# Transformer block: two gated FFNs, window attention with sinks, retention, norms

A Trainium2 kernel in raw Bass, and a series of changes to it. Each change is traced through the code, then its result is given.

The kernel runs 256 tokens of width 2048 through a half-step gated FFN, a mixing layer of window attention with sinks beside four-head retention, a second FFN and a final norm. SP streams weights into `raw`; ACT rounds each half tile into `w_hi`, DVE subtracts to get `w_lo`, and PE forms each weight product from three matmuls accumulated in the eight banks of `ps`. Halves are numbered `8 * g + k` and counted by `hi_ready`, `lo_ready` and `half_used`, with ACT and DVE running `LEAD` (4) halves in front of PE. During the twelve 448-column blocks of the input projection PE interleaves four attention quads, for which Pool stages `q_in`, `kT` and `v`. Ordering between engines is by hand-written semaphore waits, some of them on semaphores that start with a credit from `sem_inc`.

## The inputs

The reference program's inputs, by name, type and shape:

~~~text
x: float32 [1, 256, 2048]
norm_ffn1_w: float32 [1, 2048]
ffn1_w_gate: float32 [1, 2048, 5632]
ffn1_w_up: float32 [1, 2048, 5632]
ffn1_w_down: float32 [1, 5632, 2048]
norm_mix_w: float32 [1, 2048]
w_in: float32 [1, 2048, 5376]
attn_sinks: float32 [1, 16]
ret_gn_w: float32 [1, 1024]
w_out: float32 [1, 2048, 2048]
norm_ffn2_w: float32 [1, 2048]
ffn2_w_gate: float32 [1, 2048, 5632]
ffn2_w_up: float32 [1, 2048, 5632]
ffn2_w_down: float32 [1, 5632, 2048]
norm_final_w: float32 [2048]
~~~

## The kernel

This version passes the check below. Parts that the changes do not touch are left out, as marked.

~~~python
from contextlib import ExitStack
import numpy as np
import concourse.bass as bass
from concourse import mybir
P = 128
D = 2048
SEQ = 256
T = SEQ // P
KT = D // P
F = 5632
W = 512
NF = F // W
ND = D // W
D_IN = 5376
WI = 448
NI = D_IN // WI
CH = 64
HD = 64
KV = 2
QUAD = 4
NQ = 16 // QUAD
RH = 4
RD = 256
A_K, A_V, R_Q, R_V, R_G = 1024, 1152, 1280, 3328, 4352
EPS = 1e-6
RAW = 4
LEAD = 4
HALF = 2 * W
G_FFN = [0, 3 * NF + NI + 4]
G_IN = 3 * NF
G_OUT = G_IN + NI
HALVES = 8 * (G_FFN[1] + 3 * NF)
X_FFN = [2, 2 + 4 * NF + 8]
X_OUT = 2 + 4 * NF
FFN1, MIX, FFN2, FINAL = range(4)
ALU = mybir.AluOpType
ACT = mybir.ActivationFunctionType
AX = mybir.AxisListType
F32 = mybir.dt.float32
F32R = mybir.dt.float32r
BF16 = mybir.dt.bfloat16
def build(nc, x_d, norms_d, g1, u1, d1, w_in, sinks_d, gn_d, w_out, g2, u2, d2, fw_d, ident_d, cos_d, sin_d,
          decay_d, out_d):
    ffn_w = [(g1, u1, d1), (g2, u2, d2)]
    with ExitStack() as ctx:
        def sb(name, shape, dt=F32, stack=ctx):
            return stack.enter_context(nc.sbuf_tensor(name, shape, dt))
        def sem(name):
            return ctx.enter_context(nc.semaphore(name))
# ... lines 50 to 60 left out
        gn_w = sb("gn_w", [P, 8])
        sinks = sb("sinks", [P, NQ * T * QUAD])
        neg_sinks = sb("neg_sinks", [P, NQ * T * QUAD])
        cos = sb("cos", [P, T, RD // 2])
        sin = sb("sin", [P, T, RD // 2])
        decay = sb("decay", [P, RH, 3 * P])
        junk = sb("junk", [P, T, W], BF16)
        sq = sb("sq", [P, 4, T, ND])
        ms = sb("ms", [P, 4, T])
        ms_eps = sb("ms_eps", [P, 4, T])
        rstd = sb("rstd", [P, 4, T])
        minus_half = sb("minus_half", [P, T])
        with ExitStack() as ffn:
            sg = sb("sg", [P, T, W], F32, ffn)
            h = sb("h", [P, T, W], F32, ffn)
# ... lines 76 to 105 left out
        ps = ctx.enter_context(nc.psum_tensor("ps", [P, 8, W], F32))
        B_GATE, B_UP, B_DOWN = 0, 2, 4
# ... lines 108 to 117 left out
        xT_lo_ready = sem("xT_lo_ready")
        sq_ready = sem("sq_ready")
        ms_added = sem("ms_added")
        ms_ready = sem("ms_ready")
        rstd_ready = sem("rstd_ready")
        half_const = sem("half_const")
        silu_done = sem("silu_done")
# ... lines 125 to 127 left out
        hT_lo_ready = sem("hT_lo_ready")
        x_added = sem("x_added")
        proj_ready = sem("proj_ready")
        neg_sinks_ready = sem("neg_sinks_ready")
        k_turned = sem("k_turned")
        kT_ready = sem("kT_ready")
        kT_zeroed = sem("kT_zeroed")
        v_ready = sem("v_ready")
        q_in_ready = sem("q_in_ready")
        kT_in_ready = sem("kT_in_ready")
        v_in_ready = sem("v_in_ready")
        q_turned = sem("q_turned")
        qT_ready = sem("qT_ready")
        logits_ready = sem("logits_ready")
        soft = sem("soft")
        neg_m_ready = sem("neg_m_ready")
        sink_m_ready = sem("sink_m_ready")
        probs_ready = sem("probs_ready")
        sink_e_ready = sem("sink_e_ready")
        probs_turned = sem("probs_turned")
        probsT_a = sem("probsT_a")
        probsT_b = sem("probsT_b")
        pv_done = sem("pv_done")
        att_ready = sem("att_ready")
        att_turned = sem("att_turned")
        attT_hi_ready = sem("attT_hi_ready")
        attT_lo_ready = sem("attT_lo_ready")
        rot = sem("rot")
        gate_ready = sem("gate_ready")
# ... lines 157 to 174 left out
        def f32(ap):
            return ap.bitcast(F32)
        def rot_view(half, head):
            qk = proj[:, :, R_Q:R_V].rearrange("p t (q h d) -> p t q h d", q=2, h=RH)
            return qk[:, :, :, head, half * (RD // 2):(half + 1) * (RD // 2)]
        @block.sync
        def _(sp):
            def load(g, s, src, width=W):
                if not (isinstance(g, int) and g == 0):
                    sp.wait_ge(lo_ready, 8 * g + 2 * s - 6)
                dst = raw[:, s, :].rearrange("p (k c) -> p k c", k=4)[:, :, 0:width]
                sp.dma_start(dst, src).then_inc(raw_loaded[s], 16)
            def rows(w, r0, c0, width=W):
                return w[bass.ds(r0, 4 * P), bass.ds(c0, width)].rearrange("(k p) c -> p k c", p=P)
            def load_ffn_in(f, g, i):
                for part in range(2):
                    for s in range(4):
                        load(g + part, s, rows(ffn_w[f][part], 4 * P * s, i * W))
            def load_ffn_down(f, g, i):
                for s in range(4):
                    load(g, s, rows(ffn_w[f][2], i * W, s * W))
            def load_ffn(f):
                load_ffn_in(f, G_FFN[f], 0)
                if f == 1:
                    sp.wait_ge(retT_lo_ready, RH)
                    sp.dma_start(proj[:, 0, 0:D], fw_d.partition_broadcast(P)).then_inc(fw_loaded, 16)
                with sp.Fori(1, NF) as i:
                    g = 3 * i + (G_FFN[f] - 1)
                    load_ffn_in(f, g, i)
                    load_ffn_down(f, g + 2, i - 1)
                load_ffn_down(f, G_FFN[f] + 3 * NF - 1, NF - 1)
# ... lines 206 to 229 left out
        def _(pe):
            def half(g, k, a_hi, a_lo, kt, bank, first, last, width=W):
                pe.wait_ge(lo_ready, 8 * g + (k + 1))
                for j in range(2):
                    for t in range(T):
                        out = ps[:, bank + t, 0:width]
                        xh, xl = (a[:, kt + j, t * P:(t + 1) * P] for a in (a_hi, a_lo))
                        wh, wl = (w[:, k % LEAD, j, 0:width] for w in (w_hi, w_lo))
                        pe.matmul(out, xh, wh, start=first and j == 0, stop=False)
                        pe.matmul(out, xh, wl, start=False, stop=False)
                        mm = pe.matmul(out, xl, wh, start=False, stop=last and j == 1)
                mm.then_inc(half_used, 1)
            def turn(bank, col, src):
                return pe.transpose(ps[0:src.shape[1], bank, col:col + P], src, ident[:])
            def turn_x(norm, n):
                if norm == FFN1:
                    pe.wait_ge(x_loaded[n], 16)
                else:
                    pe.wait_ge(x_added, {MIX: X_FFN[0] + 4 * (NF - 1), FFN2: X_OUT + 4}[norm] + n + 1)
                bank = (B_GATE, B_UP, B_DOWN, B_UP)[n]
                if n == 3:
                    pe.wait_ge(xT_lo_ready, 4 * norm + 2)
                elif n == 0 and norm == MIX:
                    pe.wait_ge(silu_done, T * NF)
                elif n == 1 and norm == MIX:
                    pe.wait_ge(h_ready, T * NF)
                elif n == 0 and norm == FFN2:
                    pe.wait_ge(rkT_ready, RH)
                    pe.wait_ge(rqT_ready, RH)
                elif n == 1 and norm == FFN2:
                    pe.wait_ge(retT_lo_ready, RH)
                    pe.wait_ge(y_raw_ready, T * RH)
                for j in range(4):
                    for t in range(T):
                        kt = 4 * n + j
                        mm = turn(bank + j // 2, (j % 2) * SEQ + t * P, x[:, t, kt * P:(kt + 1) * P])
                mm.then_inc(xT_turned, 1)
            def wide(norm, g, bank, width=W):
                for k in range(8):
                    if norm is not None and k % 2 == 0:
                        pe.wait_ge(xT_lo_ready, 4 * norm + k // 2 + 1)
                    half(g, k, xT_hi, xT_lo, 2 * k, bank, k == 0, k == 7, width)
            def turn_h(f, i):
                c = 11 * f + i
                pe.wait_ge(h_ready, 2 * c + 2)
                pe.wait_ge(x_added, 4 * i + (X_FFN[f] - 1))
                for b in range(2):
                    for j in range(2):
                        for t in range(T):
                            mm = turn(B_DOWN + b, j * SEQ + t * P, h[:, t, (2 * b + j) * P:(2 * b + j + 1) * P])
                    mm.then_inc(hT_turned, 1)
            def down(f, g, i, tail=False):
                c = 11 * f + i
                pe.wait_ge(hT_lo_ready, 2 * c + 2)
                for n in range(ND):
                    if n > 0:
                        pe.wait_ge(x_added, 4 * i + (X_FFN[f] + n - 1))
                    for u in range(2):
                        half(g, 2 * n + u, hT_hi, hT_lo, 2 * u, B_DOWN + 2 * (n % 2), u == 0, u == 1)
                    if tail and f == 0 and n in (1, 2):
                        turn_x(MIX, n - 1)
                if tail and f == 0:
                    turn_x(MIX, 2)
                    turn_x(MIX, 3)
            def ffn(f):
                norm = (FFN1, FFN2)[f]
                wide(norm, G_FFN[f], B_GATE)
                wide(norm, G_FFN[f] + 1, B_UP)
                with pe.Fori(1, NF) as i:
                    g = 3 * i + (G_FFN[f] - 1)
                    turn_h(f, i - 1)
                    pe.wait_ge(silu_done, 2 * i + 22 * f)
                    wide(None, g, B_GATE)
                    pe.wait_ge(h_ready, 2 * i + 22 * f)
                    wide(None, g + 1, B_UP)
                    down(f, g + 2, i - 1)
                turn_h(f, NF - 1)
                down(f, G_FFN[f] + 3 * NF - 1, NF - 1, tail=True)
            def logits(quad):
                pe.wait_ge(kT_ready, 3)
                pe.wait_ge(qT_ready, quad)
                pe.wait_ge(kT_in_ready, quad)
                for t in range(T):
                    for hh in range(QUAD):
                        for c in range(2):
                            n = CH if t == 0 and c == 0 else 2 * CH
                            mm = pe.matmul(ps[c * CH:(c + 1) * CH, B_DOWN + 2 + t, hh * P:hh * P + n],
                                           qT[:, t, hh * P + c * CH:hh * P + (c + 1) * CH],
                                           kT[:, t, c, 0:n], start=True, stop=True)
                mm.then_inc(logits_ready, 1)
            def weigh(quad):
                pe.wait_ge(probsT_a, quad)
                pe.wait_ge(probsT_b, quad)
                pe.wait_ge(v_in_ready, quad)
                for t in range(T):
                    for hh in range(QUAD):
                        for c in range(2):
                            col = (t * QUAD + hh) * HD
                            mm = pe.matmul(ps[c * CH:(c + 1) * CH, B_DOWN + 2, col:col + HD],
                                           probsT[:, t, hh * P + c * CH:hh * P + (c + 1) * CH],
                                           v[:, t, c, :], start=True, stop=True)
                mm.then_inc(pv_done, 1)
            def in_projection():
                def pair(i, quad=None):
                    if quad is not None:
                        pe.wait_ge(kT_ready, 3)
                        pe.wait_ge(q_in_ready, quad)
                        for t in range(T):
                            for hh in range(QUAD):
                                mm = turn(B_DOWN + t, hh * P, q_in[:, t, hh * HD:(hh + 1) * HD])
                        mm.then_inc(q_turned, 1)
                    for e in range(2):
                        pe.wait_ge(proj_ready, 2 * i + (e + 1))
                        for k in range(8):
                            if quad is None and k % 2 == 0:
                                pe.wait_ge(xT_lo_ready, 4 * MIX + k // 2 + 1)
                            if quad is not None and (e, k) == (0, 1):
                                pe.wait_ge(attT_lo_ready, quad)
                            half(2 * i + (G_IN + e), k, xT_hi, xT_lo, 2 * k, B_GATE + 2 * e, k == 0, k == 7, WI)
                            if quad is not None and (e, k) == (0, 1):
                                logits(quad)
                            if quad is not None and (e, k) == (0, 6):
                                pe.wait_ge(probs_ready, quad)
                                for t in range(T):
                                    for hh in range(QUAD):
                                        mm = turn(B_DOWN + t, hh * P, probs[:, t, hh, :])
                                mm.then_inc(probs_turned, 1)
                            if quad is not None and (e, k) == (1, 1):
                                weigh(quad)
                            if quad is not None and (e, k) == (1, 4):
                                pe.wait_ge(att_ready, quad)
                                for k2 in range(2):
                                    for t in range(T):
                                        mm = turn(B_DOWN + 3, k2 * SEQ + t * P, att[:, t, k2 * P:(k2 + 1) * P])
                                mm.then_inc(att_turned, 1)
                with pe.Fori(0, 2) as i:
                    pair(i)
                pe.wait_ge(proj_ready, 2 + 3)
                for g in range(KV):
                    for t in range(T):
                        mm = turn(B_DOWN, (g * T + t) * P, proj[:, t, A_K + g * HD:A_K + (g + 1) * HD])
                mm.then_inc(k_turned, 1)
                pe.wait_ge(kT_ready, 3)
                with pe.Fori(1, NQ + 1) as quad:
                    pair(quad + 1, quad)
            def retention_start(hd):
                pe.wait_ge(rot, 6 * (hd + 1))
                pe.wait_ge(proj_ready, 2 + NI)
                if hd:
                    pe.wait_ge(rqT_ready, hd)
                    pe.wait_ge(rkT_ready, hd)
                for qk in range(2):
                    for dt in range(2):
                        for t in range(T):
                            c0 = R_Q + qk * RH * RD + hd * RD + dt * P
                            mm = turn(B_GATE + qk, dt * SEQ + t * P, proj[:, t, c0:c0 + P])
                mm.then_inc(rqk_turned, 1)
            def retention_scores(hd):
                pe.wait_ge(rqT_ready, hd + 1)
                pe.wait_ge(rkT_ready, hd + 1)
                if hd:
                    pe.wait_ge(retT_lo_ready, hd)
                for m in range(T):
                    for dt in range(2):
                        mm = pe.matmul(ps[:, B_UP, 2 * P * m:2 * P * m + SEQ - m * P], rkT[:, dt, m * P:(m + 1) * P],
                                       rqT[:, dt, m * P:SEQ], start=dt == 0, stop=dt == 1)
                mm.then_inc(scores_done, 1)
            def retention_out(hd):
                pe.wait_ge(scores_ready, hd + 1)
                if hd:
                    pe.wait_ge(y_raw_ready, T * hd)
                for t in range(T):
                    for m in range(t + 1):
                        c0 = 2 * P * m + (t - m) * P
                        mm = pe.matmul(ps[:, B_UP + 1, t * RD:(t + 1) * RD], scores[:, c0:c0 + P],
                                       proj[:, m, R_V + hd * RD:R_V + (hd + 1) * RD], start=m == 0, stop=m == t)
                mm.then_inc(ret_done, 1)
            def retention_turn(hd):
                pe.wait_ge(y_ready, hd + 1)
                for k2 in range(2):
                    for t in range(T):
                        mm = turn(B_UP, k2 * SEQ + t * P, y[:, t, k2 * P:(k2 + 1) * P])
                mm.then_inc(y_turned, 1)
            for n in range(ND):
                if n == 0:
                    pe.wait_ge(consts_loaded, 32)
                turn_x(FFN1, n)
            ffn(0)
            in_projection()
            pe.wait_ge(attT_lo_ready, 1 + NQ)
            for n in range(ND):
                retention_start(n)
                if n >= 2:
                    pe.wait_ge(x_added, X_OUT + n - 1)
                for k in range(4):
                    half(G_OUT, 4 * n + k, attT_hi, attT_lo, 2 * k, B_DOWN + 2 * (n % 2), k == 0, k == 3)
# ... lines 426 to 431 left out
            for n in range(ND):
                pe.wait_ge(x_added, X_OUT + 4 + n - 1)
                for k in range(4):
                    half(G_OUT + 2, 4 * n + k, xT_hi, xT_lo, 8 + 2 * k, B_DOWN + 2 * (n % 2), k == 0, k == 3)
                    if k == 1 and n in (1, 2):
                        turn_x(FFN2, n - 1)
            turn_x(FFN2, 2)
# ... lines 439 to 441 left out
        def _(act):
            def split(g, k, first=False):
                g, k = g + k // 8, k % 8
                s = k // 2
                if not first:
                    act.wait_ge(half_used, 8 * g + (k + 1 - LEAD))
                if k % 2 == 0:
                    act.wait_ge(raw_loaded[s], 16 * g + 16)
                dst = w_hi[:, k % LEAD, :, :].rearrange("p k c -> p (k c)")
                act.activation(dst, raw[:, s, (k % 2) * HALF:(k % 2 + 1) * HALF], ACT.Copy).then_inc(hi_ready, 1)
            def position(g, k):
                if not (isinstance(g, int) and 8 * g + k + LEAD >= HALVES):
                    split(g, k + LEAD)
            def xT(norm, n):
                act.wait_ge(xT_turned, 4 * norm + n + 1)
                bank = (B_GATE, B_UP, B_DOWN, B_UP)[n]
                for j in range(4):
                    kt = 4 * n + j
                    a = act.activation(xT_hi[:, kt, :], ps[:, bank + j // 2, (j % 2) * SEQ:(j % 2 + 1) * SEQ],
                                       ACT.Copy, scale=norms[:, norm, kt:kt + 1])
                a.then_inc(xT_hi_ready, 1)
            def squares(norm, n):
                if norm == FFN1:
                    act.wait_ge(x_loaded[n], 16)
                else:
                    act.wait_ge(x_added, {MIX: X_FFN[0] + 4 * (NF - 1), FFN2: X_OUT + 4,
                                          FINAL: X_FFN[1] + 4 * (NF - 1)}[norm] + n + 1)
                for t in range(T):
                    c = T * (4 * norm + n) + t
                    if c >= T:
                        act.wait_ge(sq_ready, c - T + 1)
                    act.activation(junk[:, t, :], x[:, t, n * W:(n + 1) * W], ACT.Square,
                                   accum_out=sq[:, norm, t, n:n + 1]).then_inc(sq_ready, 1)
            def silu(f, g, i):
                act.wait_ge(half_used, 8 * g + 8)
                for t in range(T):
                    if not (isinstance(i, int) and f == 0):
                        act.wait_ge(h_ready, 2 * i + (22 * f + t - 1))
                    act.activation(sg[:, t, :], ps[:, B_GATE + t, :], ACT.Silu,
                                   scale=rstd[:, (FFN1, FFN2)[f], t:t + 1]).then_inc(silu_done, 1)
            def hT(f, i):
                for b in range(2):
                    act.wait_ge(hT_turned, 2 * i + (22 * f + b + 1))
                    act.activation(hT_hi[:, 2 * b:2 * b + 2, :].rearrange("p k s -> p (k s)"), ps[:, B_DOWN + b, :],
                                   ACT.Copy).then_inc(hT_hi_ready, 1)
            def ffn(f):
                g0 = G_FFN[f]
                for k in range(16):
                    position(g0, k)
                    if k == 7:
                        act.wait_ge(rstd_ready, (FFN1, FFN2)[f] + 1)
                        silu(f, g0, 0)
                with act.Fori(1, NF) as i:
                    g = 3 * i + (g0 - 1)
                    for k in range(24):
                        position(g, k)
                        if k == 0:
                            hT(f, i - 1)
                        if k == 7:
                            silu(f, g, i)
                g = g0 + 3 * NF - 1
                hT(f, NF - 1)
                for k in range(8):
                    position(g, k)
                    if f == 0:
                        if k in (3, 5):
                            xT(MIX, (k - 3) // 2)
                            squares(MIX, (k - 3) // 2)
                        if k == 7:
                            for n in (2, 3):
                                xT(MIX, n)
                            for n in (2, 3):
                                squares(MIX, n)
                    elif k % 2:
                        squares(FINAL, k // 2)
            def proj_out(b, bank):
                act.wait_ge(half_used, 8 * b + (8 * G_IN + 8))
                for t in range(T):
                    a = act.activation(proj[:, t, bass.ds(b * WI, WI)], ps[:, bank + t, 0:WI], ACT.Copy,
                                       scale=rstd[:, MIX, t:t + 1])
                a.then_inc(proj_ready, 1)
            def in_pair(i, j=None):
                for k in range(16):
                    position(2 * i + G_IN, k)
                    if k == 7:
                        proj_out(2 * i, B_GATE)
                    if k == 15:
                        proj_out(2 * i + 1, B_UP)
                    if j is None:
                        continue
                    if k == 0:
                        act.wait_ge(q_turned, j + 1)
                        act.activation(qT.rearrange("p t c -> p (t c)"),
                                       ps[0:HD, B_DOWN:B_DOWN + 2, :].rearrange("p t c -> p (t c)"),
                                       ACT.Copy).then_inc(qT_ready, 1)
                    if k == 2:
                        act.wait_ge(neg_m_ready, j + 1)
                        for t in range(T):
                            for hh in range(QUAD):
                                c = t * QUAD + hh
                                a = act.activation(probs[:, t, hh, :], ps[:, B_DOWN + 2 + t, hh * P:(hh + 1) * P],
                                                   ACT.Exp, bias=neg_m[:, c:c + 1], scale=HD ** -0.5,
                                                   accum_out=den[:, c:c + 1])
                        a.then_inc(probs_ready, 1)
                        act.wait_ge(sink_m_ready, j + 1)
                        act.activation(sink_e[:], sink_m[:], ACT.Exp).then_inc(sink_e_ready, 1)
                    if k == 6:
                        act.wait_ge(probs_turned, j + 1)
                        act.activation(probsT[:, 0, :], ps[:, B_DOWN, :], ACT.Copy).then_inc(probsT_a, 1)
                    if k == 12:
                        act.wait_ge(att_turned, j + 1)
                        act.activation(attT_hi[:, bass.ds(2 * j, 2), :], ps[:, B_DOWN + 3, :].rearrange(
                            "p (k s) -> p k s", k=2), ACT.Copy).then_inc(attT_hi_ready, 1)
            act.wait_ge(consts_loaded, 32)
            for n in range(ND):
                xT(FFN1, n)
                squares(FFN1, n)
                split(0, n, first=True)
            ffn(0)
            act.sem_inc(proj_ready, 2)
            act.wait_ge(rstd_ready, MIX + 1)
            with act.Fori(0, 2) as i:
                in_pair(i)
            with act.Fori(0, NQ) as j:
                in_pair(j + 2, j)
            for n in range(ND):
                for k in range(4):
                    position(G_OUT, 4 * n + k)
                    if k == 0:
                        act.wait_ge(rqk_turned, n + 1)
                        act.activation(rqT.rearrange("p k s -> p (k s)"), ps[:, B_GATE, :],
                                       ACT.Copy).then_inc(rqT_ready, 1)
                        gate = proj[:, :, R_G + n * RD:R_G + (n + 1) * RD]
                        if n == 0:
                            act.wait_ge(proj_ready, 2 + NI)
                        act.activation(gate, gate, ACT.Silu).then_inc(gate_ready, 1)
                    if k == 2:
                        act.wait_ge(gn_ready, n + 1)
                        act.wait_ge(y_raw_ready, T * (n + 1))
                        if n:
                            act.wait_ge(y_turned, n)
# ... lines 583 to 603 left out
        def _(dve):
            def split(g, k):
                g, k = g + k // 8, k % 8
                dve.wait_ge(hi_ready, 8 * g + (k + 1))
                flat = "p k c -> p (k c)"
                dve.tensor_tensor(w_lo[:, k % LEAD, :, :].rearrange(flat),
                                  raw[:, k // 2, (k % 2) * HALF:(k % 2 + 1) * HALF],
                                  f32(w_hi[:, k % LEAD, :, :].rearrange(flat)), ALU.subtract).then_inc(lo_ready, 1)
            def position(g, k):
                if not (isinstance(g, int) and 8 * g + k + LEAD >= HALVES):
                    split(g, k + LEAD)
            def xT(norm, n):
                dve.wait_ge(xT_hi_ready, 4 * norm + n + 1)
                bank = (B_GATE, B_UP, B_DOWN, B_UP)[n]
                for j in range(4):
                    kt = 4 * n + j
                    a = dve.scalar_tensor_tensor(out=xT_lo[:, kt, :],
                                                 in0=ps[:, bank + j // 2, (j % 2) * SEQ:(j % 2 + 1) * SEQ],
                                                 scalar=norms[:, norm, kt:kt + 1], in1=f32(xT_hi[:, kt, :]),
                                                 op0=ALU.mult, op1=ALU.subtract)
                a.then_inc(xT_lo_ready, 1)
            def mean_square(norm):
                dve.wait_ge(sq_ready, T * (4 * norm + 4))
                dve.tensor_reduce(ms[:, norm, :], sq[:, norm, :, :], AX.X, ALU.add).then_inc(ms_added, 1)
                dve.wait_ge(ms_added, norm + 1)
                dve.tensor_scalar(ms_eps[:, norm, :], ms[:, norm, :], 1.0 / D, EPS, ALU.mult,
                                  ALU.add).then_inc(ms_ready, 1)
            def gated(f, g, i):
                dve.wait_ge(half_used, 8 * g + 16)
                for t in range(T):
                    dve.wait_ge(silu_done, 2 * i + (22 * f + t + 1))
                    if not (isinstance(i, int) and f == 0) and t == 0:
                        dve.wait_ge(hT_turned, 2 * i + 22 * f)
                    dve.scalar_tensor_tensor(out=h[:, t, :], in0=ps[:, B_UP + t, :],
                                             scalar=rstd[:, (FFN1, FFN2)[f], t:t + 1], in1=sg[:, t, :],
                                             op0=ALU.mult, op1=ALU.mult).then_inc(h_ready, 1)
            def hT(f, i):
                for b in range(2):
                    dve.wait_ge(hT_hi_ready, 2 * i + (22 * f + b + 1))
                    dve.tensor_tensor(hT_lo[:, 2 * b:2 * b + 2, :].rearrange("p k s -> p (k s)"),
                                      ps[:, B_DOWN + b, :],
                                      f32(hT_hi[:, 2 * b:2 * b + 2, :].rearrange("p k s -> p (k s)")),
                                      ALU.subtract).then_inc(hT_lo_ready, 1)
            def add(g, k, n, scale):
                dve.wait_ge(half_used, 8 * g + (k + 1))
                for t in range(T):
                    xb = x[:, t, n * W:(n + 1) * W]
                    a = dve.scalar_tensor_tensor(out=xb, in0=ps[:, B_DOWN + 2 * (n % 2) + t, :], scalar=scale,
                                                 in1=xb, op0=ALU.mult, op1=ALU.add)
                a.then_inc(x_added, 1)
            def ffn(f):
                g0 = G_FFN[f]
                for k in range(16):
                    position(g0, k)
                    if k == 15:
                        dve.wait_ge(rstd_ready, (FFN1, FFN2)[f] + 1)
                        gated(f, g0, 0)
                with dve.Fori(1, NF) as i:
                    g = 3 * i + (g0 - 1)
                    for k in range(24):
                        position(g, k)
                        if k == 0:
                            hT(f, i - 1)
                        if k == 15:
                            gated(f, g, i)
                        if k >= 16 and k % 2:
                            add(g, k, (k - 16) // 2, 0.5)
                g = g0 + 3 * NF - 1
                hT(f, NF - 1)
                for k in range(8):
                    position(g, k)
                    if k % 2:
                        add(g, k, k // 2, 0.5)
                    if f == 0 and k in (3, 5):
                        xT(MIX, (k - 3) // 2)
                    if f == 0 and k == 7:
                        xT(MIX, 2)
                        xT(MIX, 3)
                        mean_square(MIX)
            def in_pair(i, j=None):
                for k in range(16):
                    position(2 * i + G_IN, k)
                    if j is None:
                        continue
                    if k == 1:
                        dve.wait_ge(logits_ready, j + 1)
                        first = ps[0:CH, B_DOWN + 2, :].rearrange("p (h c) -> p h c", h=QUAD)
                        dve.memset(first[:, :, CH:2 * CH], -3.0e38).then_inc(soft, 1)
                        dve.wait_ge(soft, 4 * j + 1)
                        dve.tensor_reduce(lmax[:], ps[:, B_DOWN + 2:B_DOWN + 4, :].rearrange(
                            "p t (h c) -> p (t h) c", h=QUAD), AX.X, ALU.max).then_inc(soft, 1)
                        dve.wait_ge(soft, 4 * j + 2)
                        dve.scalar_tensor_tensor(out=neg_m[:], in0=lmax[:], scalar=-HD ** -0.5,
                                                 in1=neg_sinks[:, bass.ds(8 * j, 8)], op0=ALU.mult,
                                                 op1=ALU.min).then_inc(neg_m_ready, 1)
                        dve.wait_ge(neg_m_ready, j + 1)
                        dve.tensor_tensor(sink_m[:], sinks[:, bass.ds(8 * j, 8)], neg_m[:],
                                          ALU.add).then_inc(sink_m_ready, 1)
                    if k == 6:
                        dve.wait_ge(sink_e_ready, j + 1)
                        dve.tensor_tensor(den2[:], den[:], sink_e[:], ALU.add).then_inc(soft, 1)
                        dve.wait_ge(soft, 4 * j + 3)
                        dve.reciprocal(rden[:], den2[:]).then_inc(soft, 1)
                        dve.wait_ge(probs_turned, j + 1)
                        dve.tensor_copy(probsT[:, 1, :], ps[:, B_DOWN + 1, :]).then_inc(probsT_b, 1)
                    if k == 9:
                        dve.wait_ge(pv_done, j + 1)
                        dve.wait_ge(soft, 4 * j + 4)
                        dve.tensor_tensor(att[:].rearrange("p t (h d) -> p (t h) d", h=QUAD),
                                          ps[:, B_DOWN + 2, :].rearrange("p (h d) -> p h d", d=HD),
                                          rden[:].unsqueeze(2).to_broadcast([P, T * QUAD, HD]),
                                          ALU.mult).then_inc(att_ready, 1)
                    if k == 12:
                        dve.wait_ge(attT_hi_ready, j + 1)
                        dve.tensor_tensor(attT_lo[:, bass.ds(2 * j, 2), :],
                                          ps[:, B_DOWN + 3, :].rearrange("p (k s) -> p k s", k=2),
                                          f32(attT_hi[:, bass.ds(2 * j, 2), :]),
                                          ALU.subtract).then_inc(attT_lo_ready, 1)
            dve.sem_inc(x_added, X_FFN[0])
            dve.sem_inc(attT_lo_ready, 1)
            dve.wait_ge(mix_consts, 16 * 5)
            dve.tensor_scalar(neg_sinks[:], sinks[:], -1.0, None, ALU.mult).then_inc(neg_sinks_ready, 1)
            dve.wait_ge(consts_loaded, 32)
            for n in range(ND):
                xT(FFN1, n)
                split(0, n)
            mean_square(FFN1)
            ffn(0)
            with dve.Fori(0, 2) as i:
                in_pair(i)
            dve.wait_ge(k_turned, 1)
            dve.wait_ge(kT_zeroed, 1)
            turned = ps[0:HD, B_DOWN, :].rearrange("p (g t c) -> p g t c", g=KV, t=T)
            dve.tensor_copy(kT_all[:, :, :, 1, :], turned).then_inc(kT_ready, 1)
            dve.tensor_copy(kT_all[:, :, :, 0, 0:CH], turned[:, :, :, 0:CH]).then_inc(kT_ready, 1)
            dve.tensor_copy(kT_all[:, :, 1, 0, CH:2 * CH], turned[:, :, 0, CH:2 * CH]).then_inc(kT_ready, 1)
            dve.wait_ge(neg_sinks_ready, 1)
            with dve.Fori(0, NQ) as j:
                in_pair(j + 2, j)
            for n in range(ND):
# ... lines 744 to 787 left out
            mean_square(FINAL)
            dve.wait_ge(rstd_ready, FINAL + 1)
            dve.wait_ge(fw_loaded, 16)
            for t in range(T):
# ... lines 792 to 797 left out
        def _(pool):
            def rsqrt_of_norm(norm):
                pool.wait_ge(ms_ready, norm + 1)
                pool.tensor_tensor(rstd[:, norm, :], ms_eps[:, norm, :], minus_half[:],
                                   ALU.pow).then_inc(rstd_ready, 1)
            def stage(j):
                again = not isinstance(j, int)
                if again:
                    pool.wait_ge(q_turned, j)
                    pool.wait_ge(v_in_ready, j)
                pool.tensor_copy(q_in[:], proj[:, :, bass.ds(j * QUAD * HD, QUAD * HD)]).then_inc(q_in_ready, 1)
                if again:
                    pool.wait_ge(logits_ready, j)
                pool.wait_ge(q_in_ready, j + 1)
                pool.tensor_copy(kT[:], kT_all[:, bass.ds(j // 2, 1), :, :, :].rearrange(
                    "p g t v c -> p (g t) v c")).then_inc(kT_in_ready, 1)
                if again:
                    pool.wait_ge(pv_done, j)
                pool.wait_ge(kT_in_ready, j + 1)
                pool.tensor_copy(v[:], v_all[:, bass.ds(j // 2, 1), :, :, :].rearrange(
                    "p g t v c -> p (g t) v c")).then_inc(v_in_ready, 1)
            def rotate(hd):
                t1, t2 = rot_view(0, hd), rot_view(1, hd)
                c, s = (a[:].unsqueeze(2).to_broadcast([P, T, 2, RD // 2]) for a in (cos, sin))
                step = 6 * hd
                if hd:
                    pool.wait_ge(rot, step)
                pool.tensor_tensor(rot_a, t1, s, ALU.mult).then_inc(rot, 1)
                pool.tensor_tensor(rot_b, t2, s, ALU.mult).then_inc(rot, 1)
                pool.wait_ge(rot, step + 2)
                pool.tensor_tensor(t1, t1, c, ALU.mult).then_inc(rot, 1)
                pool.tensor_tensor(t2, t2, c, ALU.mult).then_inc(rot, 1)
                pool.wait_ge(rot, step + 4)
                pool.tensor_tensor(t1, t1, rot_b, ALU.subtract).then_inc(rot, 1)
                pool.tensor_tensor(t2, t2, rot_a, ALU.add).then_inc(rot, 1)
            def rsqrt_of_head(hd):
                pool.wait_ge(mv_ready, T * (hd + 1))
                pool.tensor_scalar(var_eps[:, hd, :], mv[:, hd, :, 1], EPS, None, ALU.add).then_inc(var_eps_ready, 1)
                pool.wait_ge(var_eps_ready, hd + 1)
                pool.tensor_tensor(gn_rstd[:, hd, :], var_eps[:, hd, :], minus_half[:], ALU.pow).then_inc(gn_ready, 1)
            pool.memset(minus_half[:], -0.5).then_inc(half_const, 1)
            pool.wait_ge(half_const, 1)
            rsqrt_of_norm(FFN1)
            rsqrt_of_norm(MIX)
            pool.wait_ge(rstd_ready, MIX + 1)
            pool.memset(kT_all[:, :, 0, 0, CH:2 * CH], 0.0).then_inc(kT_zeroed, 1)
            pool.wait_ge(kT_zeroed, 1)
            pool.memset(v_all[CH:P, :, 0, 0, :], 0.0).then_inc(v_ready, 1)
            pool.wait_ge(proj_ready, 2 + 3)
            pool.wait_ge(v_ready, 1)
            vals = proj[:, :, A_V:R_Q].rearrange("p t (g d) -> p g t d", g=KV)
            pool.tensor_copy(v_all[:, :, :, 1, :], vals).then_inc(v_ready, 1)
            pool.wait_ge(v_ready, 2)
            pool.tensor_copy(v_all[0:CH, :, :, 0, :], vals[0:CH]).then_inc(v_ready, 1)
            pool.wait_ge(v_ready, 3)
            pool.tensor_copy(v_all[CH:P, :, 1, 0, :], vals[CH:P, :, 0, :]).then_inc(v_ready, 1)
            pool.wait_ge(kT_ready, 3)
            pool.wait_ge(v_ready, 4)
            stage(0)
            with pool.Fori(1, NQ) as j:
                stage(j)
            pool.wait_ge(v_in_ready, NQ)
            pool.wait_ge(proj_ready, 2 + 8)
            pool.wait_ge(mix_consts, 16 * 5)
            pool.wait_ge(logits_ready, NQ)
            for hd in range(RH):
                rotate(hd)
            for hd in range(RH):
                rsqrt_of_head(hd)
            rsqrt_of_norm(FFN2)
            rsqrt_of_norm(FINAL)
def constants():
    inv = np.float32(10000.0) ** (-np.arange(0, RD, 2, dtype=np.float32) / np.float32(RD))
    ang = np.arange(SEQ, dtype=np.float32)[:, None] * inv.astype(np.float32)[None, :]
    by_token = [f(ang).astype(np.float32).reshape(T, P, RD // 2).transpose(1, 0, 2) for f in (np.cos, np.sin)]
    log_gamma = np.log(1.0 - 2.0 ** (-5.0 - np.arange(RH, dtype=np.float64)))
    n = np.arange(SEQ)
    dist = n[None, :] - n[:, None]
    full = np.where(dist >= 0, np.exp(log_gamma[:, None, None] * np.maximum(dist, 0)), 0.0) * RD ** -0.5
    tiles = np.concatenate([full[:, 0:P, :], full[:, P:SEQ, P:SEQ]], axis=2)
    return {"ident": np.eye(P, dtype=np.float32), "cos": by_token[0], "sin": by_token[1],
            "decay": tiles.transpose(1, 0, 2).astype(np.float32)}
def kernel(**inputs):
    import concourse.bacc as bacc
    from concourse.bass_utils import run_bass_kernel_spmd
    a = {k: np.asarray(v) for k, v in inputs.items()}
    def by_feature(w, n):
        return w.reshape(n, P).T
    arrays = {
# ... lines 887 to 889 left out
        "w_in": a["w_in"][0],
        "sinks": np.broadcast_to(a["attn_sinks"].reshape(1, NQ, 1, QUAD), (P, NQ, T, QUAD)).reshape(P, -1),
        "gn": by_feature(a["ret_gn_w"], 8),
        "w_out": a["w_out"][0],
# ... lines 894 to 899 left out
    for name, arr in arrays.items():
        arr = np.ascontiguousarray(arr)
        feed[f"in_{name}"] = arr
        args.append(nc.dram_tensor(f"in_{name}", arr.shape, mybir.dt.from_np(arr.dtype), kind="ExternalInput").ap())
    out = nc.dram_tensor("out", (SEQ, D), F32, kind="ExternalOutput").ap()
# ... lines 905 to 908 left out
~~~

## The check

Each version is built for the chip and then run in the instruction-level simulator with its race detector on. The run must end, and the outputs must be finite and agree with the reference within bounds. A version can fail by a data race (a PSUM bank conflict among them), a semaphore race, a deadlock, NaN or inf, wrong values, a read of memory that it has not written, or a refusal by the build. The simulator fills memory that was never written with NaN and refuses most reads of bytes that still belong to an earlier tile.

## Change 1, to the kernel above

~~~diff
--- before.py
+++ after.py
@@ -30,8 +30,8 @@
 G_IN = 3 * NF
 G_OUT = G_IN + NI
 HALVES = 8 * (G_FFN[1] + 3 * NF)
-X_FFN = [2, 2 + 4 * NF + 8]
-X_OUT = 2 + 4 * NF
+X_FFN = [1, 1 + 4 * NF + 8]
+X_OUT = 1 + 4 * NF
 FFN1, MIX, FFN2, FINAL = range(4)
 ALU = mybir.AluOpType
 ACT = mybir.ActivationFunctionType
@@ -339,12 +339,12 @@
                                 mm = turn(B_DOWN + t, hh * P, q_in[:, t, hh * HD:(hh + 1) * HD])
                         mm.then_inc(q_turned, 1)
                     for e in range(2):
-                        pe.wait_ge(proj_ready, 2 * i + (e + 1))
+                        pe.wait_ge(proj_ready, 2 * i + e)
                         for k in range(8):
                             if quad is None and k % 2 == 0:
                                 pe.wait_ge(xT_lo_ready, 4 * MIX + k // 2 + 1)
                             if quad is not None and (e, k) == (0, 1):
-                                pe.wait_ge(attT_lo_ready, quad)
+                                pe.wait_ge(attT_lo_ready, quad - 1)
                             half(2 * i + (G_IN + e), k, xT_hi, xT_lo, 2 * k, B_GATE + 2 * e, k == 0, k == 7, WI)
                             if quad is not None and (e, k) == (0, 1):
                                 logits(quad)
@@ -364,7 +364,7 @@
                                 mm.then_inc(att_turned, 1)
                 with pe.Fori(0, 2) as i:
                     pair(i)
-                pe.wait_ge(proj_ready, 2 + 3)
+                pe.wait_ge(proj_ready, 4)
                 for g in range(KV):
                     for t in range(T):
                         mm = turn(B_DOWN, (g * T + t) * P, proj[:, t, A_K + g * HD:A_K + (g + 1) * HD])
@@ -374,7 +374,7 @@
                     pair(quad + 1, quad)
             def retention_start(hd):
                 pe.wait_ge(rot, 6 * (hd + 1))
-                pe.wait_ge(proj_ready, 2 + NI)
+                pe.wait_ge(proj_ready, 1 + NI)
                 if hd:
                     pe.wait_ge(rqT_ready, hd)
                     pe.wait_ge(rkT_ready, hd)
@@ -416,7 +416,7 @@
                 turn_x(FFN1, n)
             ffn(0)
             in_projection()
-            pe.wait_ge(attT_lo_ready, 1 + NQ)
+            pe.wait_ge(attT_lo_ready, NQ)
             for n in range(ND):
                 retention_start(n)
                 if n >= 2:
@@ -536,6 +536,7 @@
                                        ACT.Copy).then_inc(qT_ready, 1)
                     if k == 2:
                         act.wait_ge(neg_m_ready, j + 1)
+                        act.wait_ge(probs_turned, j)
                         for t in range(T):
                             for hh in range(QUAD):
                                 c = t * QUAD + hh
@@ -558,7 +559,7 @@
                 squares(FFN1, n)
                 split(0, n, first=True)
             ffn(0)
-            act.sem_inc(proj_ready, 2)
+            act.sem_inc(proj_ready, 1)
             act.wait_ge(rstd_ready, MIX + 1)
             with act.Fori(0, 2) as i:
                 in_pair(i)
@@ -573,7 +574,7 @@
                                        ACT.Copy).then_inc(rqT_ready, 1)
                         gate = proj[:, :, R_G + n * RD:R_G + (n + 1) * RD]
                         if n == 0:
-                            act.wait_ge(proj_ready, 2 + NI)
+                            act.wait_ge(proj_ready, 1 + NI)
                         act.activation(gate, gate, ACT.Silu).then_inc(gate_ready, 1)
                     if k == 2:
                         act.wait_ge(gn_ready, n + 1)
@@ -719,8 +720,7 @@
                                           ps[:, B_DOWN + 3, :].rearrange("p (k s) -> p k s", k=2),
                                           f32(attT_hi[:, bass.ds(2 * j, 2), :]),
                                           ALU.subtract).then_inc(attT_lo_ready, 1)
-            dve.sem_inc(x_added, X_FFN[0])
-            dve.sem_inc(attT_lo_ready, 1)
+            dve.sem_inc(x_added, 1)
             dve.wait_ge(mix_consts, 16 * 5)
             dve.tensor_scalar(neg_sinks[:], sinks[:], -1.0, None, ALU.mult).then_inc(neg_sinks_ready, 1)
             dve.wait_ge(consts_loaded, 32)
@@ -801,19 +801,12 @@
                 pool.tensor_tensor(rstd[:, norm, :], ms_eps[:, norm, :], minus_half[:],
                                    ALU.pow).then_inc(rstd_ready, 1)
             def stage(j):
-                again = not isinstance(j, int)
-                if again:
-                    pool.wait_ge(q_turned, j)
-                    pool.wait_ge(v_in_ready, j)
+                pool.wait_ge(q_turned, j)
                 pool.tensor_copy(q_in[:], proj[:, :, bass.ds(j * QUAD * HD, QUAD * HD)]).then_inc(q_in_ready, 1)
-                if again:
-                    pool.wait_ge(logits_ready, j)
-                pool.wait_ge(q_in_ready, j + 1)
+                pool.wait_ge(logits_ready, j)
                 pool.tensor_copy(kT[:], kT_all[:, bass.ds(j // 2, 1), :, :, :].rearrange(
                     "p g t v c -> p (g t) v c")).then_inc(kT_in_ready, 1)
-                if again:
-                    pool.wait_ge(pv_done, j)
-                pool.wait_ge(kT_in_ready, j + 1)
+                pool.wait_ge(pv_done, j)
                 pool.tensor_copy(v[:], v_all[:, bass.ds(j // 2, 1), :, :, :].rearrange(
                     "p g t v c -> p (g t) v c")).then_inc(v_in_ready, 1)
             def rotate(hd):
@@ -839,25 +832,18 @@
             pool.wait_ge(half_const, 1)
             rsqrt_of_norm(FFN1)
             rsqrt_of_norm(MIX)
-            pool.wait_ge(rstd_ready, MIX + 1)
             pool.memset(kT_all[:, :, 0, 0, CH:2 * CH], 0.0).then_inc(kT_zeroed, 1)
-            pool.wait_ge(kT_zeroed, 1)
             pool.memset(v_all[CH:P, :, 0, 0, :], 0.0).then_inc(v_ready, 1)
-            pool.wait_ge(proj_ready, 2 + 3)
-            pool.wait_ge(v_ready, 1)
+            pool.wait_ge(proj_ready, 4)
             vals = proj[:, :, A_V:R_Q].rearrange("p t (g d) -> p g t d", g=KV)
             pool.tensor_copy(v_all[:, :, :, 1, :], vals).then_inc(v_ready, 1)
-            pool.wait_ge(v_ready, 2)
             pool.tensor_copy(v_all[0:CH, :, :, 0, :], vals[0:CH]).then_inc(v_ready, 1)
-            pool.wait_ge(v_ready, 3)
             pool.tensor_copy(v_all[CH:P, :, 1, 0, :], vals[CH:P, :, 0, :]).then_inc(v_ready, 1)
             pool.wait_ge(kT_ready, 3)
             pool.wait_ge(v_ready, 4)
-            stage(0)
-            with pool.Fori(1, NQ) as j:
+            with pool.Fori(0, NQ) as j:
                 stage(j)
-            pool.wait_ge(v_in_ready, NQ)
-            pool.wait_ge(proj_ready, 2 + 8)
+            pool.wait_ge(proj_ready, 9)
             pool.wait_ge(mix_consts, 16 * 5)
             pool.wait_ge(logits_ready, NQ)
             for hd in range(RH):
~~~

The change lowers the starting credits of `proj_ready`, `x_added` and `attT_lo_ready` with their thresholds, adds a `probs_turned` wait, drops many Pool waits on its own semaphores, and loops `stage` from 0. Two things are to be checked: whether Pool's unwaited writes to `v_all` and `kT_all` touch disjoint bytes, and whether each `proj_ready` threshold covers the blocks its waiter needs.

Pool writes `v_all` by the memset of `v_all[CH:P, :, 0, 0, :]` and by copies into `[:, :, :, 1, :]`, `[0:CH, :, :, 0, :]` and `[CH:P, :, 1, 0, :]`. These index ranges do not meet, and `kT_all` is another tensor, so the bytes are disjoint.

The cores are not kept apart. The Trainium skill ("GPSIMD Engine Reference") states that a Q7 core starts the next Pool instruction once its own share is done. Shares are dealt 16 partitions per core from an instruction's first partition. The pow of `rsqrt_of_norm(MIX)` starts at 0, so core 4 writes `rstd` on partitions 64 to 79; the `v_all` memset starts at 64, so core 0 writes there. With the `rstd_ready` and `kT_zeroed` waits gone, both can write those partitions at once, which can corrupt data or hang Pool. The later full-height copy repeats this against the memset.

`proj_ready` starts at 1: 4 covers block 2 (columns 896 to 1343, K and V), 9 reaches column 3583, and 13 is all twelve blocks. Those thresholds hold; the core overlap is a data race.

Verdict: it fails with a data race.

Result: the version failed with a data race.

~~~text
RaceCondition: Serialization hazard (Pool instruction with Q7 core 4 writing SBUF partitions 64-79 then Pool instruction with Q7 core 0 writing SBUF partitions 64-79): the earlier instruction is Pool instruction #8 and engine Pool is only synchronized with Pool instructions through #7 when the current instruction issues; two Q7 cores both reading, or both writing, the same 16 SBUF partitions at the same time can corrupt data and hang the Pool engine (seen on trn2 hardware). Make the Pool engine wait for the earlier instruction's completion before it issues the current one.
Earlier instruction:
I-5161 :  PL TensorTensor wait:S[ms_ready]>=2 out=[dt.float32@rstd_set+2:[[8, 128], [1, 2]]] in=[dt.float32@ms_eps_set+2:[[8, 128], [1, 2]], dt.float32@minus_half_set:[[2, 128], [1, 2]]] op=AluOpType.pow  update:S[rstd_ready]++1
Current instruction:
[cut]
~~~

## Change 2, to the kernel above

~~~diff
--- before.py
+++ after.py
@@ -30,8 +30,8 @@
 G_IN = 3 * NF
 G_OUT = G_IN + NI
 HALVES = 8 * (G_FFN[1] + 3 * NF)
-X_FFN = [2, 2 + 4 * NF + 8]
-X_OUT = 2 + 4 * NF
+X_FFN = [1, 1 + 4 * NF + 8]
+X_OUT = 1 + 4 * NF
 FFN1, MIX, FFN2, FINAL = range(4)
 ALU = mybir.AluOpType
 ACT = mybir.ActivationFunctionType
@@ -339,12 +339,12 @@
                                 mm = turn(B_DOWN + t, hh * P, q_in[:, t, hh * HD:(hh + 1) * HD])
                         mm.then_inc(q_turned, 1)
                     for e in range(2):
-                        pe.wait_ge(proj_ready, 2 * i + (e + 1))
+                        pe.wait_ge(proj_ready, 2 * i + e)
                         for k in range(8):
                             if quad is None and k % 2 == 0:
                                 pe.wait_ge(xT_lo_ready, 4 * MIX + k // 2 + 1)
                             if quad is not None and (e, k) == (0, 1):
-                                pe.wait_ge(attT_lo_ready, quad)
+                                pe.wait_ge(attT_lo_ready, quad - 1)
                             half(2 * i + (G_IN + e), k, xT_hi, xT_lo, 2 * k, B_GATE + 2 * e, k == 0, k == 7, WI)
                             if quad is not None and (e, k) == (0, 1):
                                 logits(quad)
@@ -364,7 +364,7 @@
                                 mm.then_inc(att_turned, 1)
                 with pe.Fori(0, 2) as i:
                     pair(i)
-                pe.wait_ge(proj_ready, 2 + 3)
+                pe.wait_ge(proj_ready, 4)
                 for g in range(KV):
                     for t in range(T):
                         mm = turn(B_DOWN, (g * T + t) * P, proj[:, t, A_K + g * HD:A_K + (g + 1) * HD])
@@ -374,7 +374,7 @@
                     pair(quad + 1, quad)
             def retention_start(hd):
                 pe.wait_ge(rot, 6 * (hd + 1))
-                pe.wait_ge(proj_ready, 2 + NI)
+                pe.wait_ge(proj_ready, 1 + NI)
                 if hd:
                     pe.wait_ge(rqT_ready, hd)
                     pe.wait_ge(rkT_ready, hd)
@@ -416,7 +416,7 @@
                 turn_x(FFN1, n)
             ffn(0)
             in_projection()
-            pe.wait_ge(attT_lo_ready, 1 + NQ)
+            pe.wait_ge(attT_lo_ready, NQ)
             for n in range(ND):
                 retention_start(n)
                 if n >= 2:
@@ -536,6 +536,7 @@
                                        ACT.Copy).then_inc(qT_ready, 1)
                     if k == 2:
                         act.wait_ge(neg_m_ready, j + 1)
+                        act.wait_ge(probs_turned, j)
                         for t in range(T):
                             for hh in range(QUAD):
                                 c = t * QUAD + hh
@@ -558,7 +559,7 @@
                 squares(FFN1, n)
                 split(0, n, first=True)
             ffn(0)
-            act.sem_inc(proj_ready, 2)
+            act.sem_inc(proj_ready, 1)
             act.wait_ge(rstd_ready, MIX + 1)
             with act.Fori(0, 2) as i:
                 in_pair(i)
@@ -573,7 +574,7 @@
                                        ACT.Copy).then_inc(rqT_ready, 1)
                         gate = proj[:, :, R_G + n * RD:R_G + (n + 1) * RD]
                         if n == 0:
-                            act.wait_ge(proj_ready, 2 + NI)
+                            act.wait_ge(proj_ready, 1 + NI)
                         act.activation(gate, gate, ACT.Silu).then_inc(gate_ready, 1)
                     if k == 2:
                         act.wait_ge(gn_ready, n + 1)
@@ -719,8 +720,7 @@
                                           ps[:, B_DOWN + 3, :].rearrange("p (k s) -> p k s", k=2),
                                           f32(attT_hi[:, bass.ds(2 * j, 2), :]),
                                           ALU.subtract).then_inc(attT_lo_ready, 1)
-            dve.sem_inc(x_added, X_FFN[0])
-            dve.sem_inc(attT_lo_ready, 1)
+            dve.sem_inc(x_added, 1)
             dve.wait_ge(mix_consts, 16 * 5)
             dve.tensor_scalar(neg_sinks[:], sinks[:], -1.0, None, ALU.mult).then_inc(neg_sinks_ready, 1)
             dve.wait_ge(consts_loaded, 32)
@@ -843,7 +843,7 @@
             pool.memset(kT_all[:, :, 0, 0, CH:2 * CH], 0.0).then_inc(kT_zeroed, 1)
             pool.wait_ge(kT_zeroed, 1)
             pool.memset(v_all[CH:P, :, 0, 0, :], 0.0).then_inc(v_ready, 1)
-            pool.wait_ge(proj_ready, 2 + 3)
+            pool.wait_ge(proj_ready, 4)
             pool.wait_ge(v_ready, 1)
             vals = proj[:, :, A_V:R_Q].rearrange("p t (g d) -> p g t d", g=KV)
             pool.tensor_copy(v_all[:, :, :, 1, :], vals).then_inc(v_ready, 1)
@@ -853,11 +853,10 @@
             pool.tensor_copy(v_all[CH:P, :, 1, 0, :], vals[CH:P, :, 0, :]).then_inc(v_ready, 1)
             pool.wait_ge(kT_ready, 3)
             pool.wait_ge(v_ready, 4)
-            stage(0)
-            with pool.Fori(1, NQ) as j:
+            with pool.Fori(0, NQ) as j:
                 stage(j)
             pool.wait_ge(v_in_ready, NQ)
-            pool.wait_ge(proj_ready, 2 + 8)
+            pool.wait_ge(proj_ready, 9)
             pool.wait_ge(mix_consts, 16 * 5)
             pool.wait_ge(logits_ready, NQ)
             for hd in range(RH):
~~~

The change lowers the starting credits of `proj_ready`, `x_added` and `attT_lo_ready` with their thresholds, adds a `probs_turned` wait before the Exp, and folds `stage(0)` into the loop. Two things are to be checked: whether every lowered threshold names the same completed work under the new credits, and whether the waits in `stage` with threshold `j` can be met on the first pass.

`proj_ready` starts at 1 and gains one per block. PE's block b = `2 * i + e` waits for b, so blocks 0 to b - 2 are stored, and b - 2 is the block that last used the bank. K and V, columns 1024 to 1279, lie in block 2 (896 to 1343), and 1 + 3 is 4. Pool's 9 is eight blocks, to column 3583, past `R_V` at 3328; `1 + NI` is all twelve. `attT_lo_ready` starts at 0, so `quad - 1` counts the earlier quads and `NQ` all four. The printed waits on `x_added` use `X_FFN` or `X_OUT`, which drop by one with the credit. ACT waited for `probs_turned` at `j + 1` at k 6 of the preceding trip, so the new wait is already met. Each threshold names the same work.

In `pool.Fori(0, NQ)` `j` is no Python int, so `again` is true. On the first pass four waits ask for 0; `q_in_ready` and `kT_in_ready` ask for 1, supplied by the copies issued before them. Later passes ask for quad `j`, which PE completes from stage `j - 1`.

Verdict: it passes the check.

Result: the version passed the check.

## Change 3, on top of change 2

~~~diff
--- before.py
+++ after.py
@@ -64,7 +64,7 @@
         cos = sb("cos", [P, T, RD // 2])
         sin = sb("sin", [P, T, RD // 2])
         decay = sb("decay", [P, RH, 3 * P])
-        junk = sb("junk", [P, T, W], BF16)
+        junk = sb("junk", [P, W], BF16)
         sq = sb("sq", [P, 4, T, ND])
         ms = sb("ms", [P, 4, T])
         ms_eps = sb("ms_eps", [P, 4, T])
@@ -309,6 +309,8 @@
                 pe.wait_ge(kT_ready, 3)
                 pe.wait_ge(qT_ready, quad)
                 pe.wait_ge(kT_in_ready, quad)
+                pe.wait_ge(att_ready, quad - 1)
+                pe.wait_ge(attT_lo_ready, quad - 1)
                 for t in range(T):
                     for hh in range(QUAD):
                         for c in range(2):
@@ -343,8 +345,6 @@
                         for k in range(8):
                             if quad is None and k % 2 == 0:
                                 pe.wait_ge(xT_lo_ready, 4 * MIX + k // 2 + 1)
-                            if quad is not None and (e, k) == (0, 1):
-                                pe.wait_ge(attT_lo_ready, quad - 1)
                             half(2 * i + (G_IN + e), k, xT_hi, xT_lo, 2 * k, B_GATE + 2 * e, k == 0, k == 7, WI)
                             if quad is not None and (e, k) == (0, 1):
                                 logits(quad)
@@ -467,11 +467,9 @@
                     act.wait_ge(x_added, {MIX: X_FFN[0] + 4 * (NF - 1), FFN2: X_OUT + 4,
                                           FINAL: X_FFN[1] + 4 * (NF - 1)}[norm] + n + 1)
                 for t in range(T):
-                    c = T * (4 * norm + n) + t
-                    if c >= T:
-                        act.wait_ge(sq_ready, c - T + 1)
-                    act.activation(junk[:, t, :], x[:, t, n * W:(n + 1) * W], ACT.Square,
-                                   accum_out=sq[:, norm, t, n:n + 1]).then_inc(sq_ready, 1)
+                    a = act.activation(junk[:], x[:, t, n * W:(n + 1) * W], ACT.Square,
+                                       accum_out=sq[:, norm, t, n:n + 1])
+                a.then_inc(sq_ready, 1)
             def silu(f, g, i):
                 act.wait_ge(half_used, 8 * g + 8)
                 for t in range(T):
@@ -500,9 +498,10 @@
                         if k == 7:
                             silu(f, g, i)
                 g = g0 + 3 * NF - 1
-                hT(f, NF - 1)
                 for k in range(8):
                     position(g, k)
+                    if k == 0:
+                        hT(f, NF - 1)
                     if f == 0:
                         if k in (3, 5):
                             xT(MIX, (k - 3) // 2)
@@ -624,7 +623,7 @@
                                                  op0=ALU.mult, op1=ALU.subtract)
                 a.then_inc(xT_lo_ready, 1)
             def mean_square(norm):
-                dve.wait_ge(sq_ready, T * (4 * norm + 4))
+                dve.wait_ge(sq_ready, 4 * norm + 4)
                 dve.tensor_reduce(ms[:, norm, :], sq[:, norm, :, :], AX.X, ALU.add).then_inc(ms_added, 1)
                 dve.wait_ge(ms_added, norm + 1)
                 dve.tensor_scalar(ms_eps[:, norm, :], ms[:, norm, :], 1.0 / D, EPS, ALU.mult,
@@ -670,9 +669,10 @@
                         if k >= 16 and k % 2:
                             add(g, k, (k - 16) // 2, 0.5)
                 g = g0 + 3 * NF - 1
-                hT(f, NF - 1)
                 for k in range(8):
                     position(g, k)
+                    if k == 0:
+                        hT(f, NF - 1)
                     if k % 2:
                         add(g, k, k // 2, 0.5)
                     if f == 0 and k in (3, 5):
@@ -801,19 +801,12 @@
                 pool.tensor_tensor(rstd[:, norm, :], ms_eps[:, norm, :], minus_half[:],
                                    ALU.pow).then_inc(rstd_ready, 1)
             def stage(j):
-                again = not isinstance(j, int)
-                if again:
-                    pool.wait_ge(q_turned, j)
-                    pool.wait_ge(v_in_ready, j)
+                pool.wait_ge(q_turned, j)
                 pool.tensor_copy(q_in[:], proj[:, :, bass.ds(j * QUAD * HD, QUAD * HD)]).then_inc(q_in_ready, 1)
-                if again:
-                    pool.wait_ge(logits_ready, j)
-                pool.wait_ge(q_in_ready, j + 1)
+                pool.wait_ge(logits_ready, j)
                 pool.tensor_copy(kT[:], kT_all[:, bass.ds(j // 2, 1), :, :, :].rearrange(
                     "p g t v c -> p (g t) v c")).then_inc(kT_in_ready, 1)
-                if again:
-                    pool.wait_ge(pv_done, j)
-                pool.wait_ge(kT_in_ready, j + 1)
+                pool.wait_ge(pv_done, j)
                 pool.tensor_copy(v[:], v_all[:, bass.ds(j // 2, 1), :, :, :].rearrange(
                     "p g t v c -> p (g t) v c")).then_inc(v_in_ready, 1)
             def rotate(hd):
@@ -839,23 +832,17 @@
             pool.wait_ge(half_const, 1)
             rsqrt_of_norm(FFN1)
             rsqrt_of_norm(MIX)
-            pool.wait_ge(rstd_ready, MIX + 1)
             pool.memset(kT_all[:, :, 0, 0, CH:2 * CH], 0.0).then_inc(kT_zeroed, 1)
-            pool.wait_ge(kT_zeroed, 1)
             pool.memset(v_all[CH:P, :, 0, 0, :], 0.0).then_inc(v_ready, 1)
             pool.wait_ge(proj_ready, 4)
-            pool.wait_ge(v_ready, 1)
             vals = proj[:, :, A_V:R_Q].rearrange("p t (g d) -> p g t d", g=KV)
             pool.tensor_copy(v_all[:, :, :, 1, :], vals).then_inc(v_ready, 1)
-            pool.wait_ge(v_ready, 2)
             pool.tensor_copy(v_all[0:CH, :, :, 0, :], vals[0:CH]).then_inc(v_ready, 1)
-            pool.wait_ge(v_ready, 3)
             pool.tensor_copy(v_all[CH:P, :, 1, 0, :], vals[CH:P, :, 0, :]).then_inc(v_ready, 1)
             pool.wait_ge(kT_ready, 3)
             pool.wait_ge(v_ready, 4)
             with pool.Fori(0, NQ) as j:
                 stage(j)
-            pool.wait_ge(v_in_ready, NQ)
             pool.wait_ge(proj_ready, 9)
             pool.wait_ge(mix_consts, 16 * 5)
             pool.wait_ge(logits_ready, NQ)
~~~

The change shares one `junk` row, increments `sq_ready` once per chunk, moves the tail `hT` calls behind `position(g, 0)`, moves and adds waits in `logits`, and drops Pool self-waits. Two things are to be checked: whether the tail's `split` can get its `half_used` count before `hT` runs, and whether `sq_ready` at `4 * norm + 4` covers every write to `sq` that `mean_square` reads.

In the tail of `ffn(0)`, `g` is 32. ACT's `position(g, 0)` calls `split(32, 4)`, which waits for `half_used` at 257, PE's first half of group 32. That half stands in `down` behind `hT_lo_ready` at 22. DVE reaches 22 only after ACT's `hT(0, 10)`, which ACT now issues behind that split. The circle is closed, but it lies at the end of `ffn(0)`.

`squares` puts one `sq_ready` increment on the later of two activations in a strict FIFO queue, so four FFN1 chunks give the 4 that `mean_square` awaits. The count covers `sq`.

The destination `junk` decides first, because `squares(FFN1, 0)` runs before `ffn(0)`. Both trips of `t` now write the same 512 elements of `junk[:]`; the first carries no increment and the second no wait. The Trainium skill ("ScalarE: Activation LUTs") states that back-to-back ACTIVATEs overlap, so the second write is unordered against the first: a data race. The sums go to separate elements of `sq`, so on a chip the overlap disorders only the contents of `junk`.

Verdict: it fails with a data race.

Result: the version failed with a data race.

~~~text
RaceCondition: Single-core race (core 0)
WRITE(junk) without proper synchronization with prior op WRITE(junk) which is Activation instruction #5, but this WRITE is only synchronized with Activation instructions through #0.
Prior Instruction I-3162 : ACT Activation wait:S[x_loaded0]>=16 out=[dt.bfloat16@junk_set:[[512, 128], [1, 512]], dt.float32@sq_set:[[32, 128], [1, 1]]] in=[dt.float32@x_set:[[4096, 128], [1, 512]], 0, 1, 0] func=ActivationFunctionType.Square 
Current Instruction I-3163 : ACT Activation out=[dt.bfloat16@junk_set:[[512, 128], [1, 512]], dt.float32@sq_set+4:[[32, 128], [1, 1]]] in=[dt.float32@x_set+2048:[[4096, 128], [1, 512]], 0, 1, 0] func=ActivationFunctionType.Square  update:S[sq_ready]++1
~~~

## Change 4, on top of change 2

~~~diff
--- before.py
+++ after.py
@@ -801,19 +801,12 @@
                 pool.tensor_tensor(rstd[:, norm, :], ms_eps[:, norm, :], minus_half[:],
                                    ALU.pow).then_inc(rstd_ready, 1)
             def stage(j):
-                again = not isinstance(j, int)
-                if again:
-                    pool.wait_ge(q_turned, j)
-                    pool.wait_ge(v_in_ready, j)
+                pool.wait_ge(q_turned, j)
                 pool.tensor_copy(q_in[:], proj[:, :, bass.ds(j * QUAD * HD, QUAD * HD)]).then_inc(q_in_ready, 1)
-                if again:
-                    pool.wait_ge(logits_ready, j)
-                pool.wait_ge(q_in_ready, j + 1)
+                pool.wait_ge(logits_ready, j)
                 pool.tensor_copy(kT[:], kT_all[:, bass.ds(j // 2, 1), :, :, :].rearrange(
                     "p g t v c -> p (g t) v c")).then_inc(kT_in_ready, 1)
-                if again:
-                    pool.wait_ge(pv_done, j)
-                pool.wait_ge(kT_in_ready, j + 1)
+                pool.wait_ge(pv_done, j)
                 pool.tensor_copy(v[:], v_all[:, bass.ds(j // 2, 1), :, :, :].rearrange(
                     "p g t v c -> p (g t) v c")).then_inc(v_in_ready, 1)
             def rotate(hd):
@@ -855,7 +848,6 @@
             pool.wait_ge(v_ready, 4)
             with pool.Fori(0, NQ) as j:
                 stage(j)
-            pool.wait_ge(v_in_ready, NQ)
             pool.wait_ge(proj_ready, 9)
             pool.wait_ge(mix_consts, 16 * 5)
             pool.wait_ge(logits_ready, NQ)
~~~

The change removes the `again` test and Pool's waits on its own `q_in_ready`, `kT_in_ready` and `v_in_ready` from `stage`, and the `v_in_ready` wait before `rotate`. Two things are to be checked: whether `q_turned`, `logits_ready` and `pv_done` alone order each overwrite of `q_in`, `kT` and `v`, and whether `rotate` touches no bytes that the last `v` copy uses.

PE's transposes of quad `j` wait for `q_in_ready` at `j` and then raise `q_turned`. When Pool sees `q_turned` at `j`, stage `j - 1`'s `q_in` copy has finished and been read. `logits` waits for `kT_in_ready` before raising `logits_ready`, and `weigh` waits for `v_in_ready` before raising `pv_done`, so the same holds for `kT` and `v`. The three copies write three different tensors. The sources are settled before the loop by `proj_ready` at 4, `kT_ready` at 3 and `v_ready` at 4. Each copy starts at partition 0, so a given group of 16 partitions belongs to the same Q7 core every time. The three PE counts order every overwrite.

The last `v` copy reads `v_all` and writes `v`. `rotate` names columns 1280 to 3327 of `proj`, `cos`, `sin`, `rot_a` and `rot_b`; neither `v` nor `v_all` is named among its operands, though `rot_a` and `rot_b` are defined in lines left out. Its instructions also span all 128 partitions from 0, so each core finishes its own rows of the copy before it takes up the same rows in `rotate`, and no core enters another core's rows while the copy is still running. `weigh(4)` keeps its own wait on `v_in_ready`, so the copy is still complete before PE reads `v`.

Verdict: it passes the check.

Result: the version passed the check.

## Change 5, to the kernel above

~~~diff
--- before.py
+++ after.py
@@ -339,12 +339,12 @@
                                 mm = turn(B_DOWN + t, hh * P, q_in[:, t, hh * HD:(hh + 1) * HD])
                         mm.then_inc(q_turned, 1)
                     for e in range(2):
-                        pe.wait_ge(proj_ready, 2 * i + (e + 1))
+                        pe.wait_ge(proj_ready, 2 * i + e)
                         for k in range(8):
                             if quad is None and k % 2 == 0:
                                 pe.wait_ge(xT_lo_ready, 4 * MIX + k // 2 + 1)
                             if quad is not None and (e, k) == (0, 1):
-                                pe.wait_ge(attT_lo_ready, quad)
+                                pe.wait_ge(attT_lo_ready, quad - 1)
                             half(2 * i + (G_IN + e), k, xT_hi, xT_lo, 2 * k, B_GATE + 2 * e, k == 0, k == 7, WI)
                             if quad is not None and (e, k) == (0, 1):
                                 logits(quad)
~~~

The change lowers by one the thresholds at which PE waits for `proj_ready` before each input block and for `attT_lo_ready` before `logits`, leaving both starting credits as they are. Two things are to be checked: whether `proj_out` has read a bank before PE's `half` writes it again, and whether the previous quad's `attT_lo` subtraction has read bank `B_DOWN + 3` before `logits` overwrites it.

`proj_ready` starts at 2, so block b = `2 * i + e`, waiting for b, is sure of blocks 0 to b - 3 only, while its bank last held block b - 2. `half` also waits for `lo_ready`, which DVE raises after ACT's `hi_ready` for that half. ACT splits four halves in front: block `2 * i` begins at k 12 of `in_pair(i - 1)`, after `proj_out` at k 7; block `2 * i + 1` begins at k 4 of `in_pair(i)`, after `proj_out` at k 15 of the preceding pair. The Trainium skill ("PSUM — Partial Sum Buffer") states that ScalarE and VectorE queues are strict FIFO, so the read precedes the count. Blocks 0 and 1 follow `xT_lo_ready`, which covers the turned chunks.

`attT_lo_ready` starts at 1, so `quad - 1` proves `quad - 2` subtractions. `logits(quad)` follows the k 1 half of pair `quad + 1`, whose `lo_ready` comes from DVE's split at k 13 of `in_pair(quad)`. The previous quad's subtraction from `B_DOWN + 3` stands at k 12 of that same pair, in front of that split, so the bank is read first.

Verdict: it passes the check.

Result: the version passed the check.
